# A change to a kernel

A Trainium2 kernel in raw Bass. Each change is traced through the code before it is run; then its result is given, and at the end why.

## The inputs

From the reference program:

~~~python
D_MODEL = 1024
BATCH = 1
SEQ = 1024
DEPTH = 1
N_Q_HEADS = 8
N_KV_HEADS = 2
HEAD_DIM = 64
GQA_GROUP = N_Q_HEADS // N_KV_HEADS
ATTN_WIDTH = N_Q_HEADS * HEAD_DIM
KV_WIDTH = N_KV_HEADS * HEAD_DIM
WINDOW = 128
BLOCK = 128
N_BUCKETS = 32
MAX_DISTANCE = 128
POOL_WINDOWS = (2, 4, 8, 16)
N_POOL_GROUPS = len(POOL_WINDOWS)
POOL_WIDTH = D_MODEL // 2
POOL_GROUP_DIM = POOL_WIDTH // N_POOL_GROUPS
MIX_WIDTH = ATTN_WIDTH + POOL_WIDTH
IN_WIDTH = ATTN_WIDTH + 2 * KV_WIDTH + POOL_WIDTH
D_FF = 2816
MACARON_WEIGHT = 0.5
PLE_DIM = 256
EPS = 1e-6
NEG_INF = -1e30
kernel_name = "hybrid_swa_sink_pool_macaron_ple"
_drawn_inputs = setup_inputs
def setup_inputs(seed: int = 0) -> dict:
    key = jax.random.key(seed)
    ks = jax.random.split(key, 24)
    f32 = jnp.float32
    def nrm(k, shape, scale):
        return jax.random.normal(k, shape, f32) * scale
    def gain(k, shape):
        return 1.0 + 0.05 * jax.random.normal(k, shape, f32)
    L = DEPTH
    return {
        "x": nrm(ks[0], (BATCH, SEQ, D_MODEL), 1.0),
        "p": nrm(ks[1], (DEPTH, BATCH, SEQ, PLE_DIM), 1.0),
        "ffn1_norm": gain(ks[2], (L, D_MODEL)),
        "ffn1_w_gu": nrm(ks[3], (L, D_MODEL, 2 * D_FF), D_MODEL ** -0.5),
        "ffn1_w_down": nrm(ks[4], (L, D_FF, D_MODEL), D_FF ** -0.5),
        "mix_norm": gain(ks[5], (L, D_MODEL)),
        "w_in": nrm(ks[6], (L, D_MODEL, IN_WIDTH), D_MODEL ** -0.5),
        "q_norm": gain(ks[7], (L, HEAD_DIM)),
        "k_norm": gain(ks[8], (L, HEAD_DIM)),
        "rel_bias": nrm(ks[9], (N_BUCKETS, N_Q_HEADS), 0.5),
        "sinks": nrm(ks[10], (L, N_Q_HEADS), 1.0),
        "pool_w": nrm(ks[11], (L, N_POOL_GROUPS, POOL_GROUP_DIM, POOL_GROUP_DIM), POOL_GROUP_DIM ** -0.5),
        "pool_scale": gain(ks[12], (L, POOL_WIDTH)),
        "w_out": nrm(ks[13], (L, MIX_WIDTH, D_MODEL), MIX_WIDTH ** -0.5),
        "ffn2_norm": gain(ks[14], (L, D_MODEL)),
        "ffn2_w_gu": nrm(ks[15], (L, D_MODEL, 2 * D_FF), D_MODEL ** -0.5),
        "ffn2_w_down": nrm(ks[16], (L, D_FF, D_MODEL), D_FF ** -0.5),
        "ple_norm": gain(ks[17], (L, D_MODEL)),
        "ple_w_gate": nrm(ks[18], (L, D_MODEL, D_MODEL), D_MODEL ** -0.5),
        "ple_b_gate": nrm(ks[19], (L, D_MODEL), 0.02),
        "ple_w_proj": nrm(ks[20], (L, PLE_DIM, D_MODEL), PLE_DIM ** -0.5),
        "ple_post_norm": gain(ks[21], (L, D_MODEL)),
    }
def setup_inputs(seed=0):
    import zlib
    import numpy as np
    out = dict(_drawn_inputs(seed))
    spreads = {}
    factors = {'ffn1_norm': 2.8,
     'q_norm': 8.0,
     'k_norm': 8.0,
     'sinks': 178.351,
     'ffn2_norm': 3.611,
     'ple_norm': 25.298,
     'ple_b_gate': 62.304,
     'ple_post_norm': 9.432,
     'rel_bias': 3.211,
     'pool_scale': 4.248}
    for name, (base, spread) in spreads.items():
        noise = np.random.default_rng([zlib.crc32(name.encode()), seed]).standard_normal(out[name].shape)
        drawn = base * np.exp(spread * noise) if base else spread * noise
        out[name] = __import__('jax').numpy.asarray(drawn.astype(out[name].dtype))
    for name, factor in factors.items():
        out[name] = (out[name] * factor).astype(out[name].dtype)
    return out
~~~

## The kernel

This version passes the check below. Parts that the changes do not touch are left out, as marked.

~~~python
import math
from contextlib import ExitStack
import numpy as np
import concourse.bass as bass
from concourse import mybir
F32 = mybir.dt.float32
F32R = mybir.dt.float32r
ACT = mybir.ActivationFunctionType
ALU = mybir.AluOpType
P = 128
D_MODEL = 1024
SEQ = 1024
# ... lines 13 to 16 left out
N_BUCKETS = 32
# ... lines 18 to 25 left out
KT = D_MODEL // P
KH = KT // 2
PT_TILES = PLE_DIM // P
HALF = SEQ // 2
NB = SEQ // P
HB = NB // 2
# ... lines 32 to 34 left out
FT = D_FF // P
FH = FT // 2
UNIT = KT * P
SKEW = 3 * P
# ... lines 39 to 46 stand in the diff
W_GATE = W_OUT + KT
N_MIXU = 2 * N_IN + 2 * KT
# ... lines 49 to 52 left out
P1, P2, Q6, Q7, Q5, Q4, Q3 = range(7)
A21 = 7
PRODUCTS = 7
QUAD_F = [f + h * FH for f in range(FH) for h in (0, 1)]
# ... lines 57 to 60 left out
CONV_BANK = [0, 2, 6, 4, 1, 3, 5, 7]
# ... lines 62 to 81 left out
MADE = [("h", 0, k) for k in range(KT)]
# ... lines 83 to 86 left out
N_MADE = len(MADE)
# ... lines 88 to 102 left out
def mix_plan():
    def win(a, what, i=0):
        return ("win", a, what, i)
    plan = [win(0, "k"), win(0, "v"), ("qks", 0, "k", 0), ("qkn", 0, "k", 0), win(0, "q", 0), ("norm", 3)]
# ... lines 107 to 123 left out
    for u in range(NB):
# ... lines 125 to 130 left out
        plan += [("qks", 1, "k", 0)] if u == 0 else []
        plan += pooling(u)
        if u:
            plan.append(("pv", u - 1))
        plan.append(("probs", u))
    plan += [win(1, "u", NG - 1), ("pv", NB - 1)]
    for u in range(NB, 2 * NB):
        g = u - NB
        plan += [("scores", u)] + split_pool(u) + [("wout", 0, g)]
        plan += pooling(u)
# ... lines 141 to 147 stand in the diff
            plan += [("stile", k) for k in range(2 * d - 2, 2 * d) if k <= KT]
            plan += [("tprep", i) for i in range(sum(T_EARLY[:d - 1]), sum(T_EARLY[:d]))]
    return plan
# ... lines 151 to 155 left out
MAIN_AT = {s: n for n, s in enumerate(MAIN)}
# ... lines 157 to 174 left out
    kind, half = UNIT_PART[s]
# ... lines 176 to 218 left out
def program(nc, xT, pT, units, gu, wd, poolw, small, const, onehot, rel, band_row, band, hl, e_dram, actc, wdc, x1, out):
    with ExitStack() as ctx:
# ... lines 221 to 224 left out
        def place(name, shape, at, dt=F32):
            assert base <= at and at + size_of(shape) <= limit, (name, at, limit)
            return nc.alloc_sbuf_tensor_at(name, list(shape), dt, offset=at)
        KB = 1024
# ... lines 229 to 233 left out
        misc = [r3 + 10 * KB]
        def keep(name, shape):
            at = misc[0]
            misc[0] += -(-size_of(shape) // 32) * 32
# ... lines 238 to 243 stand in the diff
        def block_at(k, a):
            return r0 + 4 * KB * k + 2 * KB * a
# ... lines 246 to 250 left out
        ab, bb, cb = s_at, s_at + 32 * KB, s_at + 64 * KB
        h_hi = [place(f"h_hi{a}", (P, KT, HALF), (ab, bb)[a], F32R) for a in (0, 1)]
        h_lo = [place(f"h_lo{a}", (P, KT, HALF), (ab, bb)[a] + 16 * KB, F32R) for a in (0, 1)]
# ... lines 254 to 293 left out
        dn_hi = [place(f"dn_hi{i}", (P, 2 * HALF), ring_at[i] + 4 * KB, F32R) for i in range(RING)]
        dp = [place(f"dp{d}", (P, HALF), t_at(8) + 2 * KB * d) for d in range(KH)]
# ... lines 296 to 301 stand in the diff
        UB = HALO + HALF
        q_sb = place("q_sb", (P, HPK, SEQ), r2)
# ... lines 304 to 325 left out
        p_hi = place("p_hi", (P, PT_TILES, SEQ), bb + 8 * KB, F32R)
        p_lo = place("p_lo", (P, PT_TILES, SEQ), bb + 16 * KB, F32R)
        pj_hi = [place(f"pj_hi{i}", (P, UNIT), bb + 24 * KB + 4 * KB * i, F32R) for i in (0, 1)]
# ... lines 329 to 333 left out
        warm = place("warm", (P, HALF), cb + 32 * KB)
        gband = place("gband", (N_Q_HEADS, SKEW), cb + 24 * KB)
# ... lines 336 to 341 stand in the diff
        gs_lo = {Q7: place("gq7_lo", (P, KH, HALF), r2 + 24 * KB, F32R), Q6: place("gq6_lo", (P, KH, HALF), r2 + 56 * KB, F32R),
                 Q5: place("gq5_lo", (P, KH, HALF), ab + 16 * KB, F32R), Q3: place("gq3_lo", (P, KH, HALF), ab + 24 * KB, F32R)}
# ... lines 344 to 349 left out
        eg = place("eg", (P, 2 * KT, HALF), bb)
        re_sb = [place(f"re{a}", (P, HALF), hn_at[a]) for a in (0, 1)]
        sig_at = [g0_at[0], acc_at[0], hn_at[0], hn_at[1]]
        sig = [place(f"sig{i}", (P, HALF), sig_at[i]) for i in range(GQ)]
        def gate_bank(s, j):
            return bank[j if s == Q4 else KH + j]
# ... lines 356 to 360 left out
            return h1g_lo[:, k - KH, :] if nrm == 7 else h_lo[nrm % 2][:, k, :]
# ... lines 362 to 368 stand in the diff
            return small_sb[:, c:c + 1]
        def tok(a):
# ... lines 371 to 376 stand in the diff
        RAW_OF = {P1: B11, P2: B21, Q3: B22}
        bank = [ctx.enter_context(nc.psum_tensor(f"bank{i}", [P, 512], F32)) for i in range(8)]
        main_bank = bank[0:2]
        proj_bank, band_bank = bank[0:4], bank[4]
        score_bank, probsT_bank, pv_bank, sum_bank = bank[2:4], bank[4:6], bank[6], bank[7]
        def bank_of(q, s):
            if s in (P1, P2):
                return bank[q % 2]
# ... lines 385 to 397 left out
        def norm_bank(nrm):
            return bank[0] if nrm in (2, 6, 7) else sum_bank
        def sem(name):
            return ctx.enter_context(nc.semaphore(name))
# ... lines 402 to 406 left out
        unit_in, unit_hi, unit_lo, unit_out = sem("unit_in"), sem("unit_hi"), sem("unit_lo"), sem("unit_out")
# ... lines 408 to 423 stand in the diff
        square_made, squares_added, sum_made = sem("square_made"), sem("squares_added"), sem("sum_made")
        std_made, rstd_made = sem("std_made"), sem("rstd_made")
        h_normed, h_rounded, h_split = sem("h_normed"), sem("h_rounded"), sem("h_split")
        s_made, s_rounded, s_split = sem("s_made"), sem("s_rounded"), sem("s_split")
# ... lines 428 to 452 left out
        def h_count(nrm, k):
            return KT * H_AT[nrm] + (TOK1_POS[k] if nrm == 7 else k) + 1
# ... lines 455 to 468 left out
        def acc_count(nrm, i):
            return (KT - 1) * nrm + i
# ... lines 471 to 498 left out
        def dn_count(ph, j, k, d=KH - 1):
# ... lines 500 to 511 left out
        J = {s: j for j, s in enumerate(ORDER2)}
# ... lines 513 to 520 left out
        def _(sp):
            def unit_load(n):
# ... lines 523 to 531 left out
                sp.dma_start(plain(w_hi[s][:, :]), hl[mix_unit(n) - W_IN][:, 0:UNIT]).then_inc(w_in[s], 16)
                sp.dma_start(plain(w_lo[s][:, :]), hl[mix_unit(n) - W_IN][:, UNIT:2 * UNIT]).then_inc(w_in[s], 16)
# ... lines 534 to 713 left out
            sp.wait_ge(band_copied, 1)
            sp.dma_start(band_row, gband[:, :]).then_inc(band_row_out, 16)
            ffn(0, list(range(U_POOLW, U_MIX + SLOTS)))
            for m in range(SLOTS, N_MIXU):
                unit_load(U_MIX + m)
                if MIXU[m] == ("wout", 1, 1):
                    sp.wait_ge(scores_made, 2 * NB)
# ... lines 721 to 723 left out
            def gate_load(m):
                sp.wait_ge(main_made, len(MAIN) + UNIT_READ[m - SLOTS])
                sp.dma_start(plain(w_hi[m % SLOTS][:, :]), hl[U_GATE0 + m][:, 0:UNIT]).then_inc(w_in[m % SLOTS], 16)
                sp.dma_start(plain(w_lo[m % SLOTS][:, :]), hl[U_GATE0 + m][:, UNIT:2 * UNIT]).then_inc(w_in[m % SLOTS], 16)
# ... lines 728 to 745 left out
        def _(pool):
# ... lines 747 to 788 left out
            pool.dma_start(const_sb[:, :], const).then_inc(const_in, 16)
            pool.dma_start(rel_sb[0:N_BUCKETS, :], rel).then_inc(rel_in, 16)
# ... lines 791 to 794 left out
            for step in PLAN:
                if step[0] == "prep":
                    pool_input(*step[1:])
                elif step[0] == "win" and step[2] in ("k", "q") and QKS_AT[step[1:]] < N_PARTS:
# ... lines 799 to 801 left out
                    pool.tensor_tensor(qs_lo[j % 2][:, :], qb[j % 2][:, :], plain(qs_hi[j % 2][:, :]),
                                       ALU.subtract).then_inc(qk_split, 1)
# ... lines 804 to 806 left out
        def _(pe):
# ... lines 808 to 811 left out
            def wait_sum_bank(use):
                i = BANK7_AT[use]
                if i:
                    kind, *which = BANK7[i - 1]
                    done = {"norm": std_made, "qks": qk_std, "vt": v_copied}[kind]
                    pe.wait_ge(done, (QKS_AT[tuple(which)] if kind == "qks" else which[0]) + 1)
            def wait_main_bank(n):
# ... lines 819 to 822 left out
                        pe.wait_ge(e_copied, n - len(proj_bank) + 1)
                else:
# ... lines 825 to 841 stand in the diff
                        pe.wait_ge(h_split, h_count(nrm, k))
                    c = slice(k * P, (k + 1) * P)
                    last = three(ps[:, :], w_hi[s][:, c], w_lo[s][:, c], h_hi[a][:, k, :], h_lo[a][:, k, :],
                                 start and k == ks[0], stop and k == ks[-1])
                return last
            def eight(ps, s, a, nrm=None):
                return terms(ps, s, a, range(KT), nrm)
            def wait_first_bank(ph, q, u, a):
                b = CONV_BANK[CONV_AT[(q, u, a)]]
                if ph == 0:
                    if b < len(proj_bank):
                        pe.wait_ge(e_copied, 2 * KT - len(proj_bank) + b + 1)
                    elif b == 4:
                        pe.wait_ge(band_copied, 1)
                elif b < 2:
                    pe.wait_ge(res_added, RES_FFN + RES_MIX - 1 + b)
                elif b < 4:
                    pe.wait_ge(scores_biased, 2 * NB * HPK)
                elif b < 6:
                    pe.wait_ge(probsT_copied, 2 * NB)
                elif b == 6:
                    pe.wait_ge(attn_split, 2 * NB)
                if b == 7:
                    pe.wait_ge(std_made, 4 * ph + 2)
            def first_product(ph, n):
                q, u, a = CONV[n]
                ps = bank[CONV_BANK[n]]
# ... lines 869 to 908 left out
            def product(ph, q, s):
                n = GU_AT[(q, s)]
                ps, i = bank_of(q, s), t_slot(n)
# ... lines 912 to 920 left out
            def down(ph):
                for i in range(STEPS):
# ... lines 923 to 925 left out
                    for d in range(KH):
# ... lines 927 to 948 left out
                        last = three(bank2_of(s, d)[:, :], dn_hi[slot][:, c], dn_lo[slot][:, c],
                                     dn_hi[slot][:, 0:HALF], dn_lo[slot][:, 0:HALF],
# ... lines 951 to 957 stand in the diff
                        e_sums(1)
            def ffn(ph):
# ... lines 960 to 962 left out
                        norm_sum(5)
# ... lines 964 to 970 stand in the diff
                for d in range(KT):
# ... lines 972 to 980 left out
                                     p_hi[:, k, tok(a)], p_lo[:, k, tok(a)], k == 0, k == PT_TILES - 1)
# ... lines 982 to 991 stand in the diff
                b = u // 2
# ... lines 993 to 1004 left out
            for step in PLAN:
# ... lines 1006 to 1082 left out
                elif kind == "wout":
                    n, m, a = MAIN_AT[step], MIXU_AT[step], step[1]
                    pe.wait_ge(attn_split, NB * (a + 1))
# ... lines 1086 to 1115 left out
            for n, (s, j) in enumerate(GATE_SEQ):
# ... lines 1117 to 1119 left out
                for kk in range(KH):
                    if j == 0:
                        if s in (P1, P2):
                            pe.wait_ge(h_split, h_count(6, kk + KH * (s == P2)))
                        elif s == Q4:
                            pe.wait_ge(h_split, h_count(7, KH + kk))
# ... lines 1126 to 1135 left out
        def _(act):
            def square(nrm, i, src):
                dst = acc[nrm % 2] if i == 0 else sq[i % 2]
                if i == 0:
                    if nrm >= 2:
                        act.wait_ge(sum_made, nrm - 1)
                elif i <= 2:
                    if nrm >= 1:
                        act.wait_ge(squares_added, acc_count(nrm, 0))
# ... lines 1145 to 1156 stand in the diff
                act.wait_ge(h_normed, h_count(nrm, k))
                act.activation(rounded_of(nrm, k), hn_of(nrm, k), ACT.Copy).then_inc(h_rounded, 1)
            def round_s(ph, *what):
                act.wait_ge(s_made, made(ph, *what))
# ... lines 1161 to 1165 left out
                act.activation(operand("hi", what), source(what), ACT.Copy).then_inc(s_rounded, 1)
            def round_first(ph, n):
                q, b = n // 4, n % 4
                act.wait_ge(gu_in[q % 2], 16 * (ph * QUADS // 2 + q // 2 + 1))
                act.activation(t_hi[t_slot(n)][:, :], weight_block(q, b), ACT.Copy).then_inc(t_rounded, 1)
            def round_t(ph, q, s):
# ... lines 1172 to 1181 left out
                act.activation(t_hi[i][:, :], src, ACT.Copy).then_inc(t_rounded, 1)
            def first_gate(ph, q, a):
                act.wait_ge(gu_made, conv_count(ph, q, 0, a))
                dst = (g0, p1)[a][q]
                act.activation(dst[:, :], bank[CONV_BANK[CONV_AT[(q, 0, a)]]][:, :], ACT.Silu).then_inc(g0_made, 1)
# ... lines 1187 to 1190 left out
            def copy_p1(ph, q):
# ... lines 1192 to 1196 left out
                act.activation(p1[q % 2][:, :], bank_of(q, P1)[:, :], ACT.Copy).then_inc(p1_copied, 1)
# ... lines 1198 to 1204 left out
            def ring_round(ph, i):
# ... lines 1206 to 1210 left out
                act.activation(dn_hi[slot][:, :], d_f[slot][:, :], ACT.Copy).then_inc(dn_rounded, 1)
            def round_unit(u):
# ... lines 1213 to 1215 left out
                act.activation(unit_rounded[:, :], unit_f[:, :], ACT.Copy).then_inc(unit_hi, 1)
            def round_poolw():
                act.wait_ge(poolw_in, 16)
                act.activation(pw_hi[:, :], raw_m[:, :], ACT.Copy).then_inc(poolw_hi, 1)
            def down(ph):
                na, nb = 4 * ph + 2, 4 * ph + 3
                r = res_base(ph)
                for i in range(EARLY, STEPS):
                    ring_round(ph, i)
                    j, e = i // FH, i % FH
                    if j == J[P2] and e == 1:
                        for d in range(KH):
                            act.wait_ge(dn_made, dn_count(ph, J[P1], FH - 1, d))
                            act.activation(dp[d][:, :], bank2_of(P1, d)[:, :], ACT.Copy).then_inc(dp_made, 1)
                    elif j == J[Q6] and 3 <= e < 3 + KH:
                        k = e - 3
                        act.wait_ge(res_added, r + k + 1)
                        square(na, k, x_sb[:, k, tok(0)])
                    elif j == J[Q7] and 1 <= e <= 2:
# ... lines 1235 to 1242 stand in the diff
                            act.activation(e_root[a][:, :], bank[4 + a][:, :], ACT.Sqrt, bias=col(C_EPS),
                                           scale=1.0 / D_MODEL).then_inc(e_std, 1)
                    if ph == 0 and i == POOLW_STEP:
                        round_poolw()
                    if i > J[Q7] * FH + 9 and i - J[Q7] * FH - 10 < KT:
                        round_h(na, i - J[Q7] * FH - 10)
                for k in range(STEPS - J[Q7] * FH - 10, KT):
                    round_h(na, k)
# ... lines 1251 to 1256 stand in the diff
                for k in range(KT):
                    round_s(ph, "h", 1, k)
# ... lines 1259 to 1299 left out
            def round_pj(i):
                s, c = pj_part(i)
                act.wait_ge(pj_in[i], 16)
                act.activation(pj_hi[s][:, c], pj_raw[s][:, c], ACT.Copy).then_inc(pj_rounded, 1)
            def e_tile(n):
# ... lines 1305 to 1307 left out
                act.activation(et[n % NET][:, :], proj_bank[n % len(proj_bank)][:, :], ACT.Copy).then_inc(e_copied, 1)
# ... lines 1309 to 1333 left out
            act.activation(blk_r[:, :], blockones, ACT.Copy).then_inc(blk_made, 1)
            act.wait_ge(band_made, 1)
            act.activation(gband[:, :], band_bank[0:N_Q_HEADS, 0:SKEW], ACT.Copy).then_inc(band_copied, 1)
# ... lines 1337 to 1341 left out
            for step in PLAN:
                kind = step[0]
                if kind == "win":
                    n, a, what, i = MAIN_AT[step], *step[1:]
                    ps = main_bank[n % 2][:, :]
                    act.wait_ge(main_made, n + 1)
                    if what == "v":
                        if a:
                            act.wait_ge(v_turned, a)
                        act.activation(vT[:, :], ps, ACT.Copy).then_inc(main_copied, 1)
                    elif what == "u":
                        if a:
                            act.wait_ge(pool_in, i + 1)
                        act.activation(ub[:, i, HALO:UB], ps, ACT.Copy).then_inc(main_copied, 1)
                    else:
                        dst = k_sb[:, tok(a)] if what == "k" else q_sb[:, i, tok(a)]
                        j = QKS_AT[(a, what, i)]
                        act.activation(dst, ps, ACT.Copy).then_inc(main_copied, 1)
# ... lines 1360 to 1370 left out
                elif kind == "vt":
                    a = step[1]
                    act.wait_ge(v_turned, a + 1)
                    act.activation(v_sb[:, a * HB:(a + 1) * HB, :], sum_bank[:, :].rearrange("p (b c) -> p b c", b=HB),
                                   ACT.Copy).then_inc(v_copied, 1)
# ... lines 1376 to 1396 left out
                elif kind == "probs":
# ... lines 1398 to 1401 left out
                    for kb in ((1,) if u < 2 else (0, 1)):
                        last = act.activation(probsT[:, kb, :], probsT_bank[kb][:, :], ACT.Copy)
                    last.then_inc(probsT_copied, 1)
                elif kind == "pv":
                    u = step[1]
                    act.wait_ge(pv_made, u + 1)
                    half, at, ps = values_of(u)
                    act.activation(h_hi[half][at], ps, ACT.Copy).then_inc(attn_rounded, 1)
                elif kind == "pool":
                    n, a, g = MAIN_AT[step], *step[1:]
# ... lines 1412 to 1422 stand in the diff
            def gate_copy(j):
                act.wait_ge(main_made, gate_count(P1, j))
                act.activation(gp[j][:, :], gate_bank(P1, j)[:, :], ACT.Copy).then_inc(main_copied, 1)
# ... lines 1426 to 1434 left out
            def gate_round(s):
                for kk in range(KH):
# ... lines 1437 to 1441 left out
                    act.activation(gs_hi[s][:, kk, :], gs_source(s, kk), ACT.Copy).then_inc(h_rounded, 1)
# ... lines 1443 to 1460 left out
        def _(dve):
# ... lines 1462 to 1466 left out
            def accumulate(nrm, i):
                dve.wait_ge(square_made, sq_count(nrm, i))
                if i >= 2:
# ... lines 1470 to 1475 stand in the diff
                dve.reciprocal(r, r).then_inc(rstd_made, 1)
                dve.wait_ge(rstd_made, nrm + 1)
            def norm_tile(nrm, k):
                if nrm < 6 and h_count(nrm, k) > 2:
                    dve.wait_ge(h_split, h_count(nrm, k) - 2)
                g = C_GAIN[nrm // 2] + k
                dve.scalar_tensor_tensor(hn_of(nrm, k), x_sb[:, k, tok(nrm % 2)], col(g), rstd[nrm % 2][:, :],
                                         ALU.mult, ALU.mult).then_inc(h_normed, 1)
            def split_tile(nrm, k):
                dve.wait_ge(h_rounded, h_count(nrm, k))
                dve.tensor_tensor(low_of(nrm, k), hn_of(nrm, k), plain(rounded_of(nrm, k)), ALU.subtract).then_inc(h_split, 1)
# ... lines 1487 to 1491 left out
            def make_h(ph, a, k):
# ... lines 1493 to 1495 left out
                dve.scalar_tensor_tensor(x, x, col(C_GAIN[2 * ph] + k), rstd[a][:, :], ALU.mult, ALU.mult).then_inc(s_made, 1)
            def split_s(ph, *what):
                dve.wait_ge(s_rounded, s_count(ph, *what))
                dve.tensor_tensor(operand("lo", what), source(what), plain(operand("hi", what)), ALU.subtract).then_inc(s_split, 1)
# ... lines 1500 to 1515 left out
            def split_first(ph, n):
                i = t_slot(n)
                dve.wait_ge(t_rounded, t_count(ph, n))
                dve.tensor_tensor(t_lo[i][:, :], weight_block(n // 4, n % 4), plain(t_hi[i][:, :]), ALU.subtract).then_inc(t_split, 1)
            def split_t(ph, q, s):
# ... lines 1521 to 1524 left out
                dve.tensor_tensor(t_lo[i][:, :], src, plain(t_hi[i][:, :]), ALU.subtract).then_inc(t_split, 1)
# ... lines 1526 to 1528 left out
            def make_w2(ph, q):
                i = q % 2
                ps = product_of(ph, q, Q6)
                dve.wait_ge(p1_copied, q_count(ph, q))
                dve.wait_ge(act_made, 2 * (ph * QUADS + q - 2) + 1)
                dve.tensor_tensor(w2[i][:, :], ps, p1[i][:, :], ALU.subtract).then_inc(w2_made, 1)
            def make_w3(ph, q):
                i = q % 2
                ps = product_of(ph, q, Q7)
                dve.wait_ge(w2_made, q_count(ph, q))
                dve.wait_ge(act_made, 2 * (ph * QUADS + q - 2) + 2)
                dve.tensor_tensor(w3[i][:, :], ps, w2[i][:, :], ALU.add).then_inc(w3_made, 1)
            def make_c22(ph, q):
                i = q % 2
                ps = product_of(ph, q, Q5)
                dve.wait_ge(w3_made, q_count(ph, q))
                dve.tensor_tensor(c22[i][:, :], ps, w3[i][:, :], ALU.add).then_inc(c22_made, 1)
            def make_c21(ph, q):
                i = q % 2
                ps = product_of(ph, q, Q4)
                dve.wait_ge(c22_made, q_count(ph, q))
                dve.tensor_tensor(w3[i][:, :], ps, w3[i][:, :], ALU.subtract).then_inc(c21_made, 1)
            def make_c12(ph, q):
                i = q % 2
                ps = product_of(ph, q, Q3)
                dve.wait_ge(w3_made, q_count(ph, q))
                dve.tensor_tensor(w2[i][:, :], ps, w2[i][:, :], ALU.add).then_inc(c12_made, 1)
# ... lines 1556 to 1564 left out
            def first_act(ph, q, a):
                if ph:
                    dve.wait_ge(act_out, 16 * (FH - 1))
# ... lines 1568 to 1571 left out
                dve.tensor_tensor(acts[:, ((P1, A21), (P2, Q4))[q][a], :], (g0, p1)[a][q][:, :],
                                  bank[CONV_BANK[CONV_AT[(q, 1, a)]]][:, :], ALU.mult).then_inc(act_made, 1)
            def mix_acts(ph, j):
                done = 4 * (ph * FH + j)
                dve.wait_ge(act_made, 2 * (ph * QUADS + 2 * j + 2))
                for i, (to, one, two) in enumerate([(Q7, A21, P1), (Q5, A21, Q4), (Q6, Q4, Q7), (Q3, P2, Q6)]):
                    if i >= 2:
                        dve.wait_ge(act_mixed, done + (1 if i == 2 else 3))
                    dve.tensor_tensor(acts[:, to, :], acts[:, one, :], acts[:, two, :], ALU.subtract).then_inc(act_mixed, 1)
            def first_quads(ph):
# ... lines 1582 to 1587 left out
                for kk in range(KH):
                    dve.tensor_tensor(q7_f[:, kk, :], x_sb[:, kk, tok(1)], x_sb[:, kk, tok(0)], ALU.subtract).then_inc(s_made, 1)
                    dve.wait_ge(s_made, made(ph, "s", Q7, kk))
                    dve.tensor_tensor(x_sb[:, kk, tok(0)], x_sb[:, kk + KH, tok(1)], q7_f[:, kk, :], ALU.subtract).then_inc(s_made, 1)
# ... lines 1592 to 1669 left out
            def ring_split(ph, i):
                slot = i % RING
                dve.wait_ge(dn_rounded, ph * STEPS + i + 1)
                dve.tensor_tensor(dn_lo[slot][:, :], d_f[slot][:, :], plain(dn_hi[slot][:, :]), ALU.subtract).then_inc(dn_split, 1)
# ... lines 1674 to 1687 left out
            def split_unit(u):
                dve.wait_ge(unit_hi, u + 1)
                dve.tensor_tensor(unit_low[:, :], unit_f[:, :], plain(unit_rounded[:, :]), ALU.subtract).then_inc(unit_lo, 1)
# ... lines 1691 to 1696 left out
            def split_poolw():
                dve.wait_ge(poolw_hi, 1)
                dve.tensor_tensor(pw_lo[:, :], raw_m[:, :], plain(pw_hi[:, :]), ALU.subtract).then_inc(poolw_split, 1)
            def down(ph):
                na, nb, r = 4 * ph + 2, 4 * ph + 3, res_base(ph)
                def out_tile(a, h, d):
                    return x_sb[:, h * KH + d, tok(a)]
                def post_p2(d):
                    dve.wait_ge(dn_made, dn_count(ph, J[P2], FH - 1, d))
                    dve.wait_ge(x_back[0], 16 * KH * (ph + 1))
                    half_add(out_tile(0, 0, d), bank2_of(P2, d)[:, :]).then_inc(res_added, 1)
                def post_q6(d, i):
                    w = dp[d][:, :]
                    if i == 0:
                        dve.wait_ge(dn_made, dn_count(ph, J[Q6], FH - 1, d))
                        dve.wait_ge(dp_made, ph * KH + d + 1)
                        dve.tensor_tensor(w, bank2_of(Q6, d)[:, :], w, ALU.subtract).then_inc(w2d_made, 1)
# ... lines 1714 to 1719 left out
                def post_q5(d):
                    dve.wait_ge(dn_made, dn_count(ph, J[Q5], FH - 1, d))
                    dve.wait_ge(x_step, xs_t(ph, d, 2))
                    half_add(out_tile(1, 1, d), bank2_of(Q5, d)[:, :]).then_inc(x_step, 1)
                def post_q3(d):
                    dve.wait_ge(dn_made, dn_count(ph, J[Q3], FH - 1, d))
                    dve.wait_ge(x_step, xs_t(ph, d, 0))
                    half_add(out_tile(0, 1, d), bank2_of(Q3, d)[:, :]).then_inc(res_added, 1)
                def post_q7(d, i):
                    dve.wait_ge(dn_made, dn_count(ph, J[Q7], FH - 1, d))
# ... lines 1730 to 1735 left out
                def post_q4(d):
                    dve.wait_ge(dn_made, dn_count(ph, J[Q4], FH - 1, d))
                    dve.wait_ge(x_step, xs_q7(ph, d))
                    half_add(out_tile(1, 0, d), bank2_of(Q4, d)[:, :]).then_inc(res_added, 1)
                for i in range(EARLY, STEPS):
# ... lines 1741 to 1755 left out
                    elif j == J[Q3]:
# ... lines 1757 to 1759 left out
                    elif j == J[Q7]:
                        if e == 1:
                            for d in range(KH):
                                post_q3(d)
# ... lines 1764 to 1773 stand in the diff
                        dve.reciprocal(e_root[a][:, :], e_root[a][:, :]).then_inc(e_rstd, 1)
                    if ph == 0 and i == POOLW_STEP:
                        split_poolw()
                    if j == J[Q4]:
                        tile(na, e + 1) if e < KT else None
# ... lines 1779 to 1781 left out
                for i in range(1, KH):
                    accumulate(nb, i)
# ... lines 1784 to 1796 stand in the diff
                dve.tensor_copy(p_hi[at], p_raw[at]).then_inc(p_rounded, 1)
                dve.wait_ge(p_rounded, i + 1)
                dve.tensor_tensor(p_lo[at], p_raw[at], plain(p_hi[at]), ALU.subtract).then_inc(p_split, 1)
            def split_pj(i):
                s, c = pj_part(i)
                dve.wait_ge(pj_rounded, i + 1)
                dve.tensor_tensor(pj_lo[s][:, c], pj_raw[s][:, c], plain(pj_hi[s][:, c]), ALU.subtract).then_inc(pj_split, 1)
# ... lines 1804 to 1819 left out
            for k in range(1, KT):
                accumulate(1, k)
# ... lines 1822 to 1827 left out
            for step in PLAN:
                kind = step[0]
# ... lines 1830 to 1837 stand in the diff
                    s_tile(1, 0, step[1])
                elif kind == "tprep":
# ... lines 1840 to 1870 left out
                elif kind == "pv":
                    u = step[1]
                    half, at, ps = values_of(u)
                    dve.wait_ge(attn_rounded, u + 1)
                    dve.tensor_tensor(h_lo[half][at], ps, plain(h_hi[half][at]), ALU.subtract).then_inc(attn_split, 1)
                elif kind == "psplit":
# ... lines 1877 to 1879 left out
                    dve.scalar_tensor_tensor(h_lo[a][:, HPK + g, :], main_bank[n % 2][:, :], col(C_PSCALE + g),
                                             plain(h_hi[a][:, HPK + g, :]), ALU.mult, ALU.subtract).then_inc(pool_split, 1)
                elif kind == "wout":
# ... lines 1883 to 1887 left out
                    dve.tensor_tensor(x, x, main_bank[n % 2][:, :], ALU.add).then_inc(res_added, 1)
# ... lines 1889 to 1894 stand in the diff
            def gated_out(n):
# ... lines 1896 to 1902 left out
            def gate_split(s, kks):
                for kk in kks:
                    dve.wait_ge(h_rounded, gs_count(s, kk))
                    dve.tensor_tensor(gs_lo[s][:, kk, :], gs_source(s, kk), plain(gs_hi[s][:, kk, :]),
                                      ALU.subtract).then_inc(h_split, 1)
            def gate_w2(j):
                dve.wait_ge(main_made, gate_count(Q6, j))
                dve.tensor_tensor(gp[j][:, :], gate_bank(Q6, j)[:, :], gp[j][:, :], ALU.subtract).then_inc(gate_mixed, 1)
# ... lines 1911 to 1914 left out
            def gate_c21(j):
# ... lines 1916 to 1918 left out
                dve.tensor_tensor(gate_sig(n)[:, :], gate_bank(Q4, j)[:, :], gw[j][:, :], ALU.subtract).then_inc(gate_mixed, 1)
# ... lines 1920 to 1930 left out
            def gate_sum(s, kk):
# ... lines 1932 to 1935 left out
                if first is None:
                    dve.wait_ge(h_normed, h_count(7, kk))
                else:
                    dve.wait_ge(gs_made, gs_made_count(first, kk))
                dve.tensor_tensor(to, one, two, ALU.subtract).then_inc(gs_made, 1)
# ... lines 1941 to 1973 left out
def build(nc, xT, pT, units, gu, wd, poolw, small, const, onehot, rel, out):
# ... lines 1975 to 1978 left out
    actc = nc.dram_tensor("actc", (2, FH, P, PRODUCTS, HALF), F32, kind="Internal").ap()
    wdc = nc.dram_tensor("wdc", (2, FH, 2, P, 4, HALF // 2), F32, kind="Internal").ap()
    x1 = nc.dram_tensor("x1", (D_MODEL, SEQ), F32, kind="Internal").ap()
    program(nc, xT, pT, units, gu, wd, poolw, small, const, onehot, rel, band_row, band, hl, e_dram, actc, wdc, x1, out)
# ... lines 1983 to 1989 stand in the diff
    return c
def onehots():
    oh = np.zeros((N_BUCKETS + 1, SKEW), np.float32)
    half = N_BUCKETS // 2
    for i in range(SKEW):
        n = 2 * P - 1 - i
        if 0 <= n < WINDOW:
            b = n if n < half else min(N_BUCKETS - 1, half + int(
                math.log(n / half) / math.log(MAX_DISTANCE / half) * (N_BUCKETS - half) + 1e-9))
# ... lines 1999 to 2048 left out
~~~

## The check

Each version is built for the chip and then run in the instruction-level simulator with its race detector on. The run must end, and the outputs must be finite and agree with the reference within bounds. A version can fail by a data race, a semaphore race, a deadlock, NaN or inf, wrong values, a read of memory that it has not written, or a refusal by the build. The simulator fills memory that was never written with NaN and refuses most reads of bytes that still belong to an earlier tile.

## Change 1, to the kernel above

~~~diff
--- before.py
+++ after.py
@@ -39,8 +39,11 @@
 C_G = {"ffn1": 0, "mix": 8, "ffn2": 16, "ple": 24, "post": 32}
 C_BGATE, C_PSCALE, C_QN, C_KN, C_SINK, C_EPS, C_EPSQ = 40, 48, 52, 53, 54, 62, 63
 N_SMALL = 64
+ACCS = [("e", 0), ("e", 1)] + [("norm", n) for n in range(2, 8)]
+ACC_AT = {x: i for i, x in enumerate(ACCS)}
+E_ROUND, E_LOW = 34, 44
 C_GAIN = [C_G["ffn1"], C_G["mix"], C_G["ffn2"], C_G["ple"]]
-K_ID, K_ONES, K_BLK, K_RC = 0, P, 2 * P, 3 * P
+K_ID, K_BLK, K_RC = 0, P, 2 * P
 N_CONST = K_RC + NG * HALO
 W_PROJ, W_IN, N_IN = 0, 2, 10
 W_OUT = W_IN + N_IN
@@ -141,7 +144,7 @@
         if u > NB:
             plan.append(("pv", u - 1))
         plan.append(("probs", u))
-    plan += [("wouts",), ("pv", 2 * NB - 1), ("norm", 4)]
+    plan += [("accs",), ("wouts",), ("pv", 2 * NB - 1), ("norm", 4)]
     for d in range(KT):
         plan.append(("wout", 1, d))
         if d:
@@ -238,6 +241,8 @@
             return place(name, shape, at)
         small_sb = keep("small_sb", (P, N_SMALL))
         const_sb = keep("const_sb", (P, N_CONST))
+        ones_r = place("ones_r", (P, P), misc[0], F32R)
+        misc[0] += 4 * P
         stats = keep("stats", (P, 6, HPK))
         rel_sb = keep("rel_sb", (N_BUCKETS + 1, N_Q_HEADS))
         x_sb = place("x_sb", (P, KT, SEQ), r0)
@@ -296,6 +301,8 @@
         acc_at, rstd_at, g0_at = (r3, r3 + 4 * KB), (r3 + 2 * KB, r3 + 6 * KB), (r3 + 8 * KB, extra_at)
         acc = [place(f"acc{a}", (P, HALF), acc_at[a]) for a in (0, 1)]
         rstd = [place(f"rstd{a}", (P, HALF), rstd_at[a]) for a in (0, 1)]
+        acc_hi = [place(f"acc_hi{a}", (P, HALF), rstd_at[a], F32R) for a in (0, 1)]
+        acc_lo = [place(f"acc_lo{a}", (P, HALF), acc_at[a], F32R) for a in (0, 1)]
         p1 = [place("p1_0", (P, HALF), acc_at[0]), place("p1_1", (P, HALF), rstd_at[0])]
         unit_g = place("unit_g", (P, UNIT), acc_at[1])
         g0 = [place(f"g0_{i}", (P, HALF), g0_at[i]) for i in (0, 1)]
@@ -336,6 +343,8 @@
         oh_sb = place("oh_sb", (N_BUCKETS + 1, SKEW), t_at(TR))
         e_part = [place("e_acc", (P, HALF), acc_at[1]), place("e_part", (P, HALF), rstd_at[1])]
         e_root = [place(f"e_root{a}", (P, HALF), bb + 2 * KB * a) for a in (0, 1)]
+        e_root_lo = [place(f"e_root_lo{a}", (P, HALF), bb + 2 * KB * a, F32R) for a in (0, 1)]
+        e_root_hi = [place(f"e_root_hi{a}", (P, HALF), bb + 4 * KB + 2 * KB * a, F32R) for a in (0, 1)]
         hf = [place("h0_f", (P, KT, HALF), r2 + 40 * KB), place("h1_f", (P, KT, HALF), r2)]
         gs_hi = {Q7: place("gq7_hi", (P, KH, HALF), r2 + 16 * KB, F32R), Q6: place("gq6_hi", (P, KH, HALF), r2 + 32 * KB, F32R),
                  Q5: place("gq5_hi", (P, KH, HALF), ab, F32R), Q3: place("gq3_hi", (P, KH, HALF), ab + 8 * KB, F32R)}
@@ -362,7 +371,6 @@
         def hn_of(nrm, k):
             return hf[nrm - 6][:, k, :] if nrm >= 6 else hn[k % 2][:, :]
         ident = const_sb[:, K_ID:K_ID + P]
-        ones = const_sb[:, K_ONES:K_ONES + P]
         blockones = const_sb[:, K_BLK:K_BLK + P]
         NEGM, SM, ES, DEN, RCP, MX = range(6)
         def col(c):
@@ -371,6 +379,7 @@
             return slice(a * HALF, (a + 1) * HALF)
         def plain(ap):
             return ap.bitcast(F32)
+        ones = plain(ones_r[:, :])
         def weight_block(q, b):
             return raw[q % 2][:, b * 4 * P:(b + 1) * 4 * P]
         B11, B21, B12, B22 = range(4)
@@ -408,16 +417,17 @@
         w_in = [sem(f"w_in{i}") for i in range(SLOTS)]
         pj_in, pj_rounded, pj_split = [sem(f"pj_in{i}") for i in range(4)], sem("pj_rounded"), sem("pj_split")
         p_in, p_rounded, p_split = [sem(f"p_in{i}") for i in range(3)], sem("p_rounded"), sem("p_split")
-        warm_set = sem("warm_set")
+        ones_set = sem("ones_set")
         e_back, e_square, e_added, e_parted = (sem(n) for n in ("e_back", "e_square", "e_added", "e_parted"))
         e_root_in, e_sum, e_std, e_rstd = (sem(n) for n in ("e_root_in", "e_sum", "e_std", "e_rstd"))
-        rel_one, band_made, band_copied = sem("rel_one"), sem("band_made"), sem("band_copied")
+        band_made, band_copied = sem("band_made"), sem("band_copied")
         band_row_out, band_out = sem("band_row_out"), sem("band_out")
         bias_in = sem("bias_in")
         e_copied = sem("e_copied")
         e_moved = [sem(f"e_moved{i}") for i in range(NET)]
         re_out = [sem(f"re_out{a}") for a in (0, 1)]
         gate_gated, gate_mixed, e_scaled = sem("gate_gated"), sem("gate_mixed"), sem("e_scaled")
+        acc_rounded, acc_split = sem("acc_rounded"), sem("acc_split")
         gs_made, extra_in, unit_summed = sem("gs_made"), sem("extra_in"), sem("unit_summed")
         re_in = [sem(f"re_in{a}") for a in (0, 1)]
         main_made, main_copied, sig_made = sem("main_made"), sem("main_copied"), sem("sig_made")
@@ -825,17 +835,26 @@
                     kind, value = FREED[n - 2]
                     pe.wait_ge(freed_sem[kind], value)
             def norm_sum(nrm):
-                pe.wait_ge(squares_added, acc_count(nrm, KT - 1))
+                if nrm >= 2:
+                    pe.wait_ge(acc_split, ACC_AT[("norm", nrm)] + 1)
+                else:
+                    pe.wait_ge(squares_added, acc_count(nrm, KT - 1))
                 if nrm in (3, 7):
                     pe.wait_ge(res_added, res_base(nrm // 4) + RES_FFN)
                 if nrm not in (2, 6, 7):
                     wait_sum_bank(("norm", nrm))
-                pe.matmul(norm_bank(nrm)[:, :], ones, acc[nrm % 2][:, :], start=True, stop=True).then_inc(sum_made, 1)
+                ps = norm_bank(nrm)[:, :]
+                if nrm >= 2:
+                    pe.matmul(ps, ones_r[:, :], acc_hi[nrm % 2][:, :], start=True, stop=False)
+                    pe.matmul(ps, ones_r[:, :], acc_lo[nrm % 2][:, :], start=False, stop=True).then_inc(sum_made, 1)
+                else:
+                    pe.matmul(ps, ones, acc[nrm % 2][:, :], start=True, stop=True).then_inc(sum_made, 1)
             def e_sums(a):
-                pe.wait_ge(e_root_in, 32)
+                pe.wait_ge(acc_split, ACC_AT[("e", a)] + 1)
                 for d in range(KH):
                     pe.wait_ge(w2d_made, d + 1)
-                pe.matmul(bank[4 + a][:, :], ones, e_root[a][:, :], start=True, stop=True).then_inc(e_sum, 1)
+                pe.matmul(bank[4 + a][:, :], ones_r[:, :], e_root_hi[a][:, :], start=True, stop=False)
+                pe.matmul(bank[4 + a][:, :], ones_r[:, :], e_root_lo[a][:, :], start=False, stop=True).then_inc(e_sum, 1)
             def terms(ps, s, a, ks, nrm=None, start=True, stop=True):
                 for k in ks:
                     if nrm is not None:
@@ -951,7 +970,7 @@
                                      k == 0 and s not in (P2, Q3), k == FH - 1, s in (P2, Q3))
                         if k == FH - 1 or d == KH - 1:
                             last.then_inc(dn_made, 1)
-                    if i == J[Q7] * FH + 3:
+                    if i == J[Q7] * FH + 5:
                         norm_sum(4 * ph + 2)
                     if ph == 0 and i == E_SUM:
                         e_sums(0)
@@ -964,7 +983,7 @@
                 for q, s in GU_SEQ:
                     product(ph, q, s)
                 down(ph)
-            pe.wait_ge(warm_set, 1)
+            pe.wait_ge(ones_set, 1)
             for i in range(WARM):
                 pe.matmul(bank[5][:, :], warm[:, 0:P], warm[:, :], start=True, stop=True)
             for a in (0, 1):
@@ -982,10 +1001,11 @@
                     last.then_inc(main_made, 1)
                     if n == 6:
                         pe.wait_ge(const_in, 16)
+                        pe.wait_ge(ones_set, 3)
                         norm_sum(0)
             pe.wait_ge(oh_in, 16)
             pe.wait_ge(rel_in, 16)
-            pe.wait_ge(rel_one, 1)
+            pe.wait_ge(ones_set, 2)
             pe.matmul(band_bank[0:N_Q_HEADS, 0:SKEW], rel_sb[:, :], oh_sb[:, :], start=True, stop=True).then_inc(band_made, 1)
             ffn(0)
             def pv(u):
@@ -1145,12 +1165,18 @@
                 else:
                     act.wait_ge(squares_added, acc_count(nrm, i - 2))
                 act.activation(dst[:, :], src, ACT.Square).then_inc(square_made, 1)
+            def round_acc(nrm):
+                act.wait_ge(squares_added, acc_count(nrm, KT - 1))
+                if nrm in (4, 5):
+                    act.wait_ge(h_normed, h_count(nrm - 2, KT - 1))
+                else:
+                    act.wait_ge(s_made, (nrm // 4 + 1) * N_MADE)
+                act.activation(acc_hi[nrm % 2][:, :], acc[nrm % 2][:, :], ACT.Copy).then_inc(acc_rounded, 1)
+            def round_e(a):
+                act.wait_ge(e_root_in, 32)
+                act.activation(e_root_hi[a][:, :], e_root[a][:, :], ACT.Copy).then_inc(acc_rounded, 1)
             def std(nrm):
                 act.wait_ge(sum_made, nrm + 1)
-                if nrm in (4, 5):
-                    act.wait_ge(h_normed, h_count(nrm - 2, KT - 1))
-                elif nrm >= 2:
-                    act.wait_ge(s_made, (nrm // 4 + 1) * N_MADE)
                 act.activation(rstd[nrm % 2][:, :], norm_bank(nrm)[:, :], ACT.Sqrt, bias=col(C_EPS),
                                scale=1.0 / D_MODEL).then_inc(std_made, 1)
             def round_h(nrm, k):
@@ -1235,8 +1261,13 @@
                         for k in range(KH + 2 * e - 2, KH + 2 * e):
                             act.wait_ge(res_added, r + k + 1)
                             square(na, k, x_sb[:, k, tok(0)])
-                    elif j == J[Q7] and e == 6:
+                    elif j == J[Q7] and e == 4:
+                        round_acc(na)
+                    elif j == J[Q7] and e == 8:
                         std(na)
+                    if ph == 0 and i == E_ROUND:
+                        round_e(0)
+                        round_e(1)
                     if ph == 0 and i == E_STD:
                         for a in (0, 1):
                             act.wait_ge(e_sum, a + 1)
@@ -1251,6 +1282,7 @@
                 for i in range(KT):
                     act.wait_ge(res_added, r + KT + i + 1)
                     square(nb, i, x_sb[:, TOK1_ORDER[i], tok(1)])
+                round_acc(nb)
             def ffn(ph):
                 std(4 * ph + 1)
                 first_gate(ph, 0, 0)
@@ -1412,11 +1444,14 @@
                     act.wait_ge(main_made, n + 1)
                     act.activation(h_hi[a][:, HPK + g, :], main_bank[n % 2][:, :], ACT.Copy,
                                    scale=col(C_PSCALE + g)).then_inc(pool_rounded, 1)
+                elif kind == "accs":
+                    round_acc(4)
                 elif kind == "wout":
                     a, d = step[1:]
                     act.wait_ge(res_added, RES_FFN + a * KT + d + 1)
                     square(4 + a, d, x_sb[:, d, tok(a)])
                     act.dma_start(x1[d * P:(d + 1) * P, tok(a)], x_sb[:, d, tok(a)]).then_inc(x1_out[a], 16)
+            round_acc(5)
             for i in range(sum(T_EARLY), sum(T_EARLY) + T_GAP):
                 round_first(1, T_ITEMS[i])
             ffn(1)
@@ -1470,6 +1505,14 @@
                     dve.wait_ge(squares_added, acc_count(nrm, i - 1))
                 a = acc[nrm % 2][:, :]
                 dve.tensor_tensor(a, a, sq[i % 2][:, :], ALU.add).then_inc(squares_added, 1)
+            def split_acc(nrm):
+                a = nrm % 2
+                dve.wait_ge(acc_rounded, ACC_AT[("norm", nrm)] + 1)
+                dve.tensor_tensor(acc_lo[a][:, :], acc[a][:, :], plain(acc_hi[a][:, :]), ALU.subtract).then_inc(acc_split, 1)
+            def split_e(a):
+                dve.wait_ge(acc_rounded, ACC_AT[("e", a)] + 1)
+                dve.tensor_tensor(e_root_lo[a][:, :], e_root[a][:, :], plain(e_root_hi[a][:, :]),
+                                  ALU.subtract).then_inc(acc_split, 1)
             def reciprocal(nrm):
                 r = rstd[nrm % 2][:, :]
                 dve.wait_ge(std_made, nrm + 1)
@@ -1764,10 +1807,14 @@
                         elif e in (2, 3):
                             accumulate(na, 2 * e)
                             accumulate(na, 2 * e + 1)
-                        elif e == 9:
+                        elif e == 5:
+                            split_acc(na)
+                        elif e == 10:
                             reciprocal(na)
-                        elif e == 10:
                             tile(na, 0)
+                    if ph == 0 and i == E_LOW:
+                        split_e(0)
+                        split_e(1)
                     if ph == 0 and i in E_INV:
                         a = E_INV.index(i)
                         dve.wait_ge(e_std, a + 1)
@@ -1784,13 +1831,15 @@
                 for d in range(KH):
                     post_q4(d)
                     accumulate(nb, KH + d)
+                split_acc(nb)
             def ffn(ph):
                 first_quads(ph)
                 for q in range(2, QUADS):
                     quad(ph, q)
                 down(ph)
-            dve.memset(warm[:, :], 1.0).then_inc(warm_set, 1)
-            dve.memset(rel_sb[N_BUCKETS:N_BUCKETS + 1, :], 1.0).then_inc(rel_one, 1)
+            dve.memset(warm[:, :], 1.0).then_inc(ones_set, 1)
+            dve.memset(rel_sb[N_BUCKETS:N_BUCKETS + 1, :], 1.0).then_inc(ones_set, 1)
+            dve.memset(ones_r[:, :], 1.0).then_inc(ones_set, 1)
             def split_p(i):
                 at = (slice(0, P), i, tok(0)) if i < PT_TILES else (slice(0, P), slice(0, PT_TILES), tok(1))
                 dve.wait_ge(p_in[i], 16)
@@ -1830,8 +1879,10 @@
                 if kind == "norm":
                     nrm = step[1]
                     if nrm > 3:
-                        accumulate(nrm, KT - 1)
+                        split_acc(nrm)
                     reciprocal(nrm)
+                elif kind == "accs":
+                    accumulate(4, KT - 1)
                 elif kind == "tile":
                     tile(*step[1:])
                 elif kind == "stile":
@@ -1889,6 +1940,7 @@
                     if d >= 2:
                         accumulate(4 + a, d - 1)
             accumulate(5, KT - 1)
+            split_acc(5)
             for i in range(sum(T_EARLY), sum(T_EARLY) + T_GAP):
                 split_first(1, T_ITEMS[i])
             ffn(1)
@@ -1983,7 +2035,6 @@
 def constants():
     c = np.zeros((P, N_CONST), np.float32)
     c[:, K_ID:K_ID + P] = np.eye(P)
-    c[:, K_ONES:K_ONES + P] = 1.0
     c[:, K_BLK:K_BLK + P] = np.kron(np.eye(P // HEAD_DIM), np.ones((HEAD_DIM, HEAD_DIM)))
     for g, w in enumerate(POOL_WINDOWS):
         c[:, K_RC + g * HALO:K_RC + (g + 1) * HALO] = 1.0 / np.minimum(np.arange(HALO) + 1, w)
~~~

### Trace

1. Hunks in order.
 - Constants: `ACCS`/`ACC_AT` number the splits e0=0, e1=1, norm2=2 … norm7=7. `E_ROUND, E_LOW = 34, 44`. `K_ONES` goes, so `K_BLK` and `K_RC` move down by P.
 - `mix_plan` gains `("accs",)` before `("wouts",)`.
 - Space: `ones_r` (128x128 F32R) after `const_sb`. `acc_hi` lies on `rstd_at`, `acc_lo` on `acc_at`, `e_root_lo` on `e_root`, `e_root_hi` at bb+4 KB and bb+6 KB.
 - `ones` becomes a plain view of `ones_r`. `warm_set` and `rel_one` merge into `ones_set`. `acc_rounded` and `acc_split` are new.
 - PE: `norm_sum` (nrm>=2) and `e_sums` become two F32R matmuls each. The norm sum moves from Q7 step 3 to step 5.
 - ACT: `round_acc`, `round_e`; waits leave `std`; `std(na)` moves from e=6 to e=8.
 - DVE: `split_acc`, `split_e`, `memset(ones_r)`; reciprocal moves from e=9 to e=10.
 - `constants()` loses the ones block.

2. Space and constant layout. `const_sb` loses 128 columns, 512 bytes; `ones_r` takes `4 * P` = 512 bytes. Net growth is zero. `constants()` writes through `K_ID`, `K_BLK` and `K_RC`, so host and device columns move together.

3. `ones_set`. Could different increments meet one wait? All three come from DVE memsets in program order: warm→1, rel row→2, `ones_r`→3. The Trainium skill's PSUM page gives VectorE a strict FIFO queue. PE waits 1 before the warm matmuls, 3 before `norm_sum(0)`, 2 before the band matmul. Each value names one prefix. Every later use of `ones_r` on PE follows the wait for 3.

4. Operand forms. `acc_hi` and `e_root_hi` come from ACT Copy into F32R, like `dn_hi`. The lows come from a DVE subtract into F32R, like `dn_lo`. The subtract writes over its own first input at identical addresses, elementwise, as `reciprocal(r, r)` does. `dve.memset(ones_r[:, :], 1.0)` is the one new form: a memset whose output is F32R. The Trainium skill does not say whether that dtype is refused; nothing printed shows a refusal, so it stays a residual risk.

5. Values. The stationary is exactly 1.0 and high plus low recovers the accumulator closely, so the sum stays near the fp32 one. The first matmul has `start=True, stop=False`, the second `start=False, stop=True`, in the same bank with nothing between them on PE.

6. `acc_split` and `acc_rounded` order. In phase 0, ACT reaches e0, e1 at i=34 and norm 2 in Q7. Three printed facts place Q7 just before Q4: `tile(na, 0)` is in Q7, `tile(na, e + 1)` in Q4, and `round_h` starts at Q7+10. With FH=11 and seven products, Q7 starts at 55, so norm 2 rounds at 59. DVE splits at 44 and 60. Norm 3 follows at the end of `down`, then 4 at the plan, 5 after the loop, 6 and 7 in phase 1. Counts are 1..8 in `ACCS` order on both engines.

7. Does the Q7 chain deadlock? DVE 56 does `post_q3`; ACT 56 and 57 square tiles 4..7. DVE 57 and 58 accumulate 4..7. ACT 59 waits for that count; DVE 60 waits for ACT 59; PE after its step-60 matmuls waits for DVE 60; ACT 63 waits `sum_made`; DVE 65 takes the reciprocal and then `tile(na, 0)`; ACT 65 calls `round_h(na, 0)`. Every wait points to an earlier or equal step whose work precedes it. PE goes on after 60, so the ring keeps turning.

8. Bank 0 for norm 2 and 6. `norm_sum` there takes no `wait_sum_bank`. `acc_split` comes after DVE's `post_q3` reads, so it keeps what `squares_added` gave. Whether Q4's first matmul waits for `std` stands in left-out lines; `std` now lies at 63, still before Q4 starts at 66.

9. `acc_hi` over `rstd`. Is old rstd still being read? `round_acc` carries exactly the waits removed from `std`: `h_normed` at `h_count(nrm - 2, KT - 1)` for 4 and 5, `s_made` at N_MADE or 2*N_MADE otherwise. For nrm 2, `p1_1` shares the bytes; its DVE readers precede the accumulations behind `squares_added`. For nrm 3, `e_part` shares them; ACT has already waited `e_root_in` for 32. `unit_g` spans acc[1] and rstd[1] together, and `square(7, 0)` already writes its first half before `round_acc(7)` writes the second.

10. `std` over `acc_hi`. DVE reads `acc_hi`, increments `acc_split`, PE reads both halves, then `sum_made` on the second matmul frees `std`. `square(nrm, 0)` over `acc_lo` waits `sum_made` at nrm-1, the sum of nrm-2 on the same half. Nrm 6 waits for 5, which is norm 4's.

11. Mix plan. `wout 0 7` comes before `accs`; ACT has squared tile 7 by then. DVE at `accs` runs `accumulate(4, 7)`, ACT's `round_acc(4)` waits 4*7+7 = 35. At `norm 4` DVE calls `split_acc(4)` before `reciprocal(4)`; PE waits `acc_split` 5. `nrm > 3` skips norm 3, whose split was made in `down(0)`. PE and ACT meet `accs` with no other printed action. Norm 5: ACT `round_acc(5)` precedes `round_first`, DVE `split_acc(5)` precedes `split_first`. No cycle.

12. The e path. PE no longer waits `e_root_in`, but ACT's `round_e` does, and `acc_split` carries it. Count 1 or 2 covers e0 or e1. PE still waits `w2d_made` for all four d before writing banks 4 and 5. The later Sqrt over `e_root` waits `e_sum`, which follows the reads of both halves and DVE's split. Bytes bb+4..8 KB lie under `h_hi[1]` tiles 2 and 3; `round_h(3, k)` rewrites them only after norm 3's sum, later on PE than `e_sums`. PE product reads there ended before `dn_made` for P1, which ACT waited for at P2.

13. Could E_LOW=44 or E_ROUND=34 sit on the wrong side of `E_SUM` or of the step that makes `e_parted`? If PE blocked at `E_SUM` more than a ring before 44, or the parts were made after 34, the engines would stop. Those constants and lines are left out; the printed order 34, 44, then sum is coherent.

14. Weighing: no printed line yields a race, stale read or cycle. The riskiest new access is `acc_hi` over live `rstd`, closed by the moved waits in `round_acc`. Remaining doubts are the F32R memset (H) and the hidden e-step constants (D). Forecast: passes.

Verdict before the run: it passes the check (chance of passing: 69 in 100).

### Result

The version was refused by the build.

~~~text
AssertionError: memset: ap has dtype dt.float32r, which MEMSET cannot write (the compiler back end fails NEFF generation with NCC_IXCG864, an ISA check); memset a float32 bitcast of the access pattern instead, ap.bitcast(dt.float32), which fills it with the constant's float32 bits (a float32r matmul truncates the low 12 mantissa bits of whatever the tile holds)
  line 2097, in kernel: build(nc, *args, out)
  line 2034, in build: program(nc, xT, pT, units, gu, wd, poolw, small, const, onehot, rel, band_row, band, hl, e_dram, actc, wdc, x1, out)
  line 1495, in program: @block.vector
  line 1842, in _: dve.memset(ones_r[:, :], 1.0).then_inc(ones_set, 1)
~~~

## Trying a fix

Step 4 named this line as its residual risk: MEMSET cannot write `dt.float32r`, the dtype of `ones_r[:, :]`. The message names the cure, a float32 bitcast, and `ones = plain(ones_r[:, :])` already is one. The other two printed memsets, of `warm` and `rel_sb`, write F32.

~~~diff
--- before.py
+++ after.py
@@ -1840,5 +1840,5 @@
             dve.memset(warm[:, :], 1.0).then_inc(ones_set, 1)
             dve.memset(rel_sb[N_BUCKETS:N_BUCKETS + 1, :], 1.0).then_inc(ones_set, 1)
-            dve.memset(ones_r[:, :], 1.0).then_inc(ones_set, 1)
+            dve.memset(ones, 1.0).then_inc(ones_set, 1)
             def split_p(i):
                 at = (slice(0, P), i, tok(0)) if i < PT_TILES else (slice(0, P), slice(0, PT_TILES), tok(1))
~~~

The memset now writes a float32 view of the same bytes. The low mantissa bits of 1.0 are zero, so the float32r truncation changes nothing. Count, order and addresses stay as they were. The build stopped here, so a later fault may have been hidden: the left-out values of `E_SUM` and `E_STD` and the new overlays have not run yet. The printed waits cover them, so a pass is likely. Chance of passing: 82 in 100.

The patched version passed the check.

The build accepts the patched version and the simulator run passes, with its outputs within bounds and no race reported; it was not run on a chip. The patch cures the fault and adds no wait or other order. It gives up no part of the change, and the printed lines show no second place to mend. The moved waits and the new overlays passed together with the rest; none was tested alone. The sentence "The printed waits cover them" claimed too much: the values of `E_SUM` and `E_STD` are left out, so the printed waits alone could not rule out that the engines stop there, and the run had to show it.

## Why change 1 failed

The deciding rule comes from the build's message: a memset may not have a float32r output. Before the change, the ones were a block of `const_sb`, a plain F32 tile that a DMA fills from the host's `constants()`, so no memset had to write them. The change moves them to an F32R tile and fills that on the core. No wait, bank or count takes part.

The float32 view covers the same 512 bytes per partition, so the matmuls read the ones that the change meant to give them.

On a chip. The build refuses this version, so no program exists and nothing reaches a chip.

The trace in hindsight. Step 4 found the deciding instruction, called it "the one new form", and left it as "a residual risk" because "nothing printed shows a refusal". That left the legality of the memset open, and the forecast of a pass in step 14 is false. The printed code gave a warning short of proof: the printed writes into F32R tiles are ACT Copies, DVE subtracts and the like, a `tensor_copy`, and DMAs whose destinations are wrapped as `plain(w_hi[s][:, :])`. No printed memset had an F32R output before the change, and the new memset left the float32 view `ones` of those very bytes unused.

Step 13 overstates one detail: it calls the order "34, 44, then sum" printed, but the value of `E_SUM` stands in left-out lines.

Step 14's other doubt, the e-step constants (D), is no fault in this check: the patched version keeps `E_ROUND, E_LOW = 34, 44` and passes.

To carry over. When a change adds a float32r tile or retypes a buffer to float32r, check the output dtype of each instruction that fills it; a memset cannot write float32r, but it can write through a float32 bitcast of the tile.
